# A change to a kernel

A Trainium2 kernel in raw Bass. Each change is traced through the code before it is run; then its result is given, and at the end why.

## The inputs

From the reference program:

~~~python
D_MODEL = 1024
BATCH = 1
SEQ = 256
DEPTH = 1
CHUNK = 64
Q_BLOCK = 128
SB_HEADS = 8
SB_HEAD_DIM = 64
DA_HEADS = 4
DA_HEAD_DIM = 64
SB_WIDTH = SB_HEADS * SB_HEAD_DIM
DA_WIDTH = DA_HEADS * 2 * DA_HEAD_DIM
IN_WIDTH = 3 * SB_WIDTH + 3 * DA_WIDTH
N_BRANCH = 2
ROPE_THETA = 500000.0
ROPE_DIM = DA_HEAD_DIM // 4
D_FF = ((8 * D_MODEL // 3 + 255) // 256) * 256
EPS = 1e-6
NEG_INF = -1e30
DEPTH_2 = 2
N_A = DEPTH_2 // 2
N_B = DEPTH_2 - N_A
RMS_EPS = 1e-6
FOX_HEADS = 16
FOX_HEAD_DIM = D_MODEL // FOX_HEADS
FOX_WIDTH = FOX_HEADS * FOX_HEAD_DIM
MLA_HEADS = 16
MLA_NOPE = 64
MLA_ROPE = 32
MLA_V = 64
KV_RANK = 4 * MLA_V
Q_RANK = 12 * MLA_V
ROPE_THETA_2 = 10000.0
D_FF_2 = ((8 * D_MODEL // 3 + 255) // 256) * 256
_drawn_inputs = setup_inputs
def setup_inputs(seed=0):
    out = dict(first_inputs(seed))
    for name, value in second_inputs(seed + 1).items():
        if name != "x":
            out[name + "_2"] = value
    return out
def setup_inputs(seed=0):
    import zlib
    import numpy as np
    out = dict(_drawn_inputs(seed))
    spreads = {}
    factors = {'g_q': 4.433,
     'g_k': 5.702,
     'lam_q1': 8.0,
     'lam_k2': 2.751,
     'g_sub': 4.644,
     'b_gate': 8.0,
     'g_ffn': 3.568,
     'attn_norm_2': 6.24,
     'ffn_norm_2': 3.477,
     'kv_norm_2': 8.0,
     'ckv_norm_2': 8.0,
     'cq_norm_2': 8.0,
     'final_norm_2': 2.785}
    for name, (base, spread) in spreads.items():
        noise = np.random.default_rng([zlib.crc32(name.encode()), seed]).standard_normal(out[name].shape)
        drawn = base * np.exp(spread * noise) if base else spread * noise
        out[name] = __import__('jax').numpy.asarray(drawn.astype(out[name].dtype))
    for name, factor in factors.items():
        out[name] = (out[name] * factor).astype(out[name].dtype)
    return out
~~~

## The kernel

This version passes the check below. Parts that the changes do not touch are left out, as marked.

~~~python
from contextlib import ExitStack
import numpy as np
import concourse.bass as bass
from concourse import mybir
P = 128
TOK = 256
D = 1024
NC = D // P
DFF = ((8 * D // 3 + 255) // 256) * 256
NG = DFF // 256
SLAB = 1024
SLOTS = 6
# ... lines 13 to 15 left out
HEADS = 16
# ... lines 17 to 19 left out
SB, DA, GATE, BRANCH, WOUT, FFN1 = 0, 12, 24, 40, 48, 56
# ... lines 21 to 28 left out
GAP = UV + 2
# ... lines 30 to 37 left out
V_GQ = 88
V_GK = 89
# ... lines 40 to 43 left out
V_END = V_WF + 128
C_ID = 0
C_ONES = 128
C_PAIR = 256
# ... lines 48 to 55 left out
C_COLS = 2304
C_END = 2307
# ... lines 58 to 64 left out
def trunk(nc, xT_d, slab_d, vec_d, con_d, pos_d, out_d):
    f32, f32r, i32 = mybir.dt.float32, mybir.dt.float32r, mybir.dt.int32
    ALU, ACT = mybir.AluOpType, mybir.ActivationFunctionType
    with ExitStack() as ctx:
        def sb(name, shape, dt=f32):
            return ctx.enter_context(nc.sbuf_tensor(name, shape, dt))
        def sem(name):
            return ctx.enter_context(nc.semaphore(name))
# ... lines 73 to 78 left out
        arena = sb("arena", [P, 10240])
        arena_r = sb("arena_r", [P, 8192], f32r)
        vec = sb("vec", [P, V_END])
        con = sb("con", [P, C_END])
# ... lines 83 to 86 left out
        sq = sb("sq", [P, 2 * TOK])
# ... lines 88 to 93 left out
        soft_s = sb("soft_s", [P, 2, 384])
        soft_p = sb("soft_p", [P, 2, 384])
        soft_t = sb("soft_t", [P, 2, 384])
        tmp = sb("tmp", [P, 6, TOK])
        small = sb("small", [P, 64])
        bank = [ctx.enter_context(nc.psum_tensor(f"bank{i}", [P, 512], f32)) for i in range(8)]
        def span(t, a, n):
            return t[:, a:a + n]
        def chunks(t, a, n):
            return t[:, a:a + n * TOK].rearrange("p (c t) -> p c t", t=TOK)
        sb_q, sb_k = chunks(arena, 0, 4), chunks(arena, 1024, 4)
        sb_v = span(arena, 2048, 1024).rearrange("p (t n) -> p t n", t=2)
        da_q, da_k = chunks(arena, 3072, 4), chunks(arena, 4096, 4)
        da_v = span(arena, 5120, 1024).rearrange("p (t n) -> p t n", t=2)
        gates = chunks(arena, 6144, 16)
        fox_q, fox_k = chunks(arena, 0, 8), chunks(arena, 2048, 8)
        fox_v = span(arena, 4096, 2048).rearrange("p (t n) -> p t n", t=2)
        mla_q, mla_k = chunks(arena, 0, 16), chunks(arena, 4096, 16)
        mla_v = span(arena, 8192, 2048).rearrange("p (t n) -> p t n", t=2)
        eps_v = span(arena, 8192, TOK)
        k_rope = span(arena, 3840, TOK)
        low = chunks(arena, 9216, 4)
# ... lines 116 to 119 left out
        sp_hi, sp_lo = (span(arena_r, at, 1024).rearrange("p (e n) -> p e n", e=2) for at in (4096, 5120))
        tri = span(arena_r, 6144, 2 * P)
        pick = sb("pick", [P, HEADS], f32r)
        decay = span(arena_r, 6144, 384)
        cq_hi, cq_lo = chunks(arena_r, 0, 6), chunks(arena_r, 1536, 6)
        ckv_hi, ckv_lo = chunks(arena_r, 3072, 2), chunks(arena_r, 3584, 2)
        b_hi, b_lo = chunks(arena_r, 4096, 8), chunks(arena_r, 6144, 8)
        mo_hi, mo_lo = b_hi, b_lo
        wf = span(vec, V_WF, 128).rearrange("p (k h) -> p k h", h=HEADS)
        wf_split = sb("wf_split", [P, NC, 32], f32r)
        wf_hi, wf_lo = wf_split[:, :, 0:16], wf_split[:, :, 16:32]
# ... lines 131 to 138 stand in the diff
        in_vec, in_con, in_pos, out_done = (sem(n) for n in ("in_vec", "in_con", "in_pos", "out_done"))
        loaded = [sem(f"loaded{i}") for i in range(SLOTS)]
        hi_made, lo_made, slab_done = sem("hi_made"), sem("lo_made"), sem("slab_done")
        x_ready, ahi_ready, alo_ready = sem("x_ready"), sem("ahi_ready"), sem("alo_ready")
        bhi_ready, blo_ready = sem("bhi_ready"), sem("blo_ready")
        sum_done, r_ready, col_done, col_ready = sem("sum_done"), sem("r_ready"), sem("col_done"), sem("col_ready")
        qk_taken, v_taken = sem("qk_taken"), sem("v_taken")
        z_done, z_log, z_masked, incl_done, a_exp, a_masked, sbo_done, sbo_hi, sbo_lo = (
# ... lines 147 to 154 stand in the diff
            dn_ready, do_hi, do_lo = (
                sem(n) for n in ("ds_done", "ds_taken", "ds_exp", "dp_ready", "dt_done", "dt_taken", "do_done",
                                 "do_taken", "dms_done", "dr_ready", "dn_ready", "do_hi", "do_lo"))
        mix_ready, mhi_ready, mlo_ready = sem("mix_ready"), sem("mhi_ready"), sem("mlo_ready")
        acc_done = sem("acc_done")
        low_taken, gu_taken, gu_scaled, silu_ready, up_taken, ff_made, ffhi_ready, fflo_ready = (
            sem(n) for n in ("low_taken", "gu_taken", "gu_scaled", "silu_ready", "up_taken", "ff_made", "ffhi_ready",
                             "fflo_ready"))
        wf_ready, wfhi_ready, f_done, f_abs, f_log, f_ready, c_done, pick_ready, chi_ready, decay_ready = (
            sem(n) for n in ("wf_ready", "wfhi_ready", "f_done", "f_abs", "f_log", "f_ready", "c_done", "pick_ready",
                             "chi_ready", "decay_ready"))
        s_done, s_taken, p_exp, p_ready, t_done, t_taken, o_done, o_hi, o_lo = (
            sem(n) for n in ("s_done", "s_taken", "p_exp", "p_ready", "t_done", "t_taken", "o_done", "o_hi", "o_lo"))
        epsv_ready, latms_ready, lathi_ready, latlo_ready, latsum_done, latr_ready, latcol_done, latcol_ready = (
            sem(n) for n in ("epsv_ready", "latms_ready", "lathi_ready", "latlo_ready", "latsum_done", "latr_ready", "latcol_done",
                             "latcol_ready"))
        uq_rotated, uq_nope, uk_taken, uv_taken, rope_ready, krope_ready = (
            sem(n) for n in ("uq_rotated", "uq_nope", "uk_taken", "uv_taken", "rope_ready",
                             "krope_ready"))
        uq_rope = [sem(f"uq_rope{i}") for i in range(8)]
        fin_made = sem("fin_made")
        trig_arg, trig_ready = sem("trig_arg"), sem("trig_ready")
        out_ready, fin_squared, fin_added, fin_gained = (sem(n) for n in ("out_ready", "fin_squared", "fin_added", "fin_gained"))
        sq_made, sq_added, sq_first = sem("sq_made"), sem("sq_added"), sem("sq_first")
        silu_scaled = sem("silu_scaled")
        pick_clear, f_raw, f_turned = sem("pick_clear"), sem("f_raw"), sem("f_turned")
        swap_clear, sine_signed = sem("swap_clear"), sem("sine_signed")
        tri_made, pad_clear, sp_high, sp_low = (sem(n) for n in ("tri_made", "pad_clear", "sp_high", "sp_low"))
        dve_step, act_step = sem("dve_step"), sem("act_step")
        def latent(i):
            if i < 6:
                return span(vec, V_CQ + i, 1), cq_hi[:, i, :], cq_lo[:, i, :]
            return span(vec, V_CKV + i - 6, 1), ckv_hi[:, i - 6, :], ckv_lo[:, i - 6, :]
        def lat_bank(i):
            return half((4, 0, 1, 2)[i % 4], 0)
        def gain(m, c):
            return span(vec, V_GAIN + 8 * m + c, 1)
# ... lines 192 to 205 left out
                return bank[3 if 2 * k < MLA_ROWS else 4]
            return bank[6]
        GATE_BANK = (4, 2)
        def branch(s):
# ... lines 210 to 221 stand in the diff
            return (UQ - 3 + 3 * int(step[1]) if step[1] != "0" else G0) + "RAB".index(step[0])
        UQ_STEP = {uq_slab(kind + g): kind + g for g in "0123" for kind in "RAB"}
        def uq_raw(step):
            at = uq_slab("R" + step[1]) % SLOTS
            raw = stage[:, at:at + 3, :].rearrange("p s n -> p (s n)").rearrange("p (h b c) -> p h b c", b=6, c=P)
# ... lines 227 to 237 left out
        def uq_turned(g):
            return [tmp[:, 2 * (g % 2) + i, :] for i in range(2)]
        def add_index(m):
            return 7 * m + (6 if m > 4 else 0)
        outT, gained, squared = chunks(arena, 0, 8), chunks(arena, 2048, 8), chunks(arena, 4096, 8)
# ... lines 243 to 245 left out
        def _(sp):
            for n in range(SLOTS):
                sp.dma_start(stage[:, n, :], slab_d[n]).then_inc(loaded[n], 16)
                if n == 0:
                    sp.dma_start(vec[:, :], vec_d).then_inc(in_vec, 16)
                    for i in range(4):
                        sp.dma_start(xT[:, 2 * i:2 * i + 2, :], xT_d[:, 2 * i:2 * i + 2, :]).then_inc(in_x[i], 16)
                if n == 4:
                    sp.dma_start(con[:, :], con_d).then_inc(in_con, 16)
                    sp.dma_start(pos[:, :], pos_d).then_inc(in_pos, 16)
            def load(n, at):
                m = n - SLOTS
                sp.wait_ge(lo_made, (uq_slab("B" + UQ_STEP[m][1]) if m in UQ_STEP else m) + 1)
                if n == GAP:
                    sp.dma_start(stage[:, n % SLOTS, 0:8], slab_d[at, :, 0:8]).then_inc(loaded[n % SLOTS], 16)
                else:
                    sp.dma_start(stage[:, n % SLOTS, :], slab_d[at]).then_inc(loaded[n % SLOTS], 16)
            def rotary_rows(g):
                sp.wait_ge(uq_rotated, g + 1)
                if g == 3:
                    sp.wait_ge(krope_ready, 16)
                for j in range(4):
                    for rows, t in zip((slice(64, 96), slice(96, 128)), uq_turned(g)):
                        sp.dma_start(mla_q[rows, 4 * g + j, :], t[32 * j:32 * j + 32, :]
                                     ).then_inc(uq_rope[2 * g + j // 2], 16)
            def ffn_loads(base, first=0):
                for n in range(base, base + 5):
                    load(n, n - first)
                with sp.Fori(0, NG - 1) as i:
                    for c, shift in enumerate((1, 1, -2, 0, 0, 0)):
                        n = base + 5 + c
                        sp.wait_ge(lo_made, i * SLOTS + (n + 1 - SLOTS))
                        sp.dma_start(stage[:, n % SLOTS, :],
# ... lines 279 to 298 stand in the diff
            for n in range(FOXO, FFN2):
                load(n, n)
            ffn_loads(FFN2)
            for n in range(FFN2 + 6 * NG, FFN3):
                load(n, n + (0 if n < G0 else 4 if n < UK else -3 if n < GAP else -1))
                if n - UQ in (2, 8, 11, 14):
                    rotary_rows((2, 8, 11, 14).index(n - UQ))
            ffn_loads(FFN3, 1)
            for i, (c, count) in enumerate(OUT_PARTS[:-1]):
                sp.wait_ge(out_ready, i + 1)
                sp.dma_start(out_d[:, c:c + count, :], outT[:, c:c + count, :]).then_inc(out_done, 16)
            sp.wait_ge(out_done, 16 * len(OUT_PARTS))
        @block.tensor
        def _(pe):
            def mm(out, lhsT, rhs, start):
                return nc.tensor.matmul(out, lhsT, rhs, start=start, stop=True, skip_group_check=True)
# ... lines 315 to 358 left out
            def last_rows(n, xs, hi_ready, lo_ready, head=4):
# ... lines 360 to 366 left out
                for c in range(head):
# ... lines 368 to 370 left out
                for c in range(head):
# ... lines 372 to 374 left out
                for c in range(head):
                    ended(c, mm(acc(c), w_hi[:, s1, c * P:c * P + P], x_lo, False))
                for c in range(head, NC):
# ... lines 378 to 386 left out
            def norm_cols(source, ready, count, out, done):
                pe.wait_ge(ready, count)
                for t in range(2):
                    last = mm(out[:, t:t + 1], source[0:1, t * P:(t + 1) * P], con[0:1, C_ONES:C_ONES + 1], True)
                last.then_inc(done, 1)
            def qkv_slab(J, c, n, m):
                slot = n % SLOTS
                if c < 4:
                    if J:
                        pe.wait_ge(qk_taken, 4 * J + c - 3)
# ... lines 397 to 399 left out
                    elif J != 4 or c != 1:
                        column_slab(n, slot, qk_half(J, c))
                    return
                pe.wait_ge(lo_made, n + 1)
# ... lines 404 to 410 stand in the diff
                        x = (slice(None), 4 * (c - 4) + k, slice(t * P, t * P + P))
                        last = by_tokens(w_hi[:, slot, w], w_lo[:, slot, w], half(V_BANK, t), a_hi[x], a_lo[x],
                                         c == 4 and k == 0 and t == 0)
                last.then_inc(slab_done, 1)
            def sb_scores(c):
                pe.wait_ge(qk_taken, 8)
# ... lines 417 to 438 left out
            def pair_values(v, c, out, done):
                at = [(v[:, :, (2 * c + e) * 64:(2 * c + e + 1) * 64], out[64 * e:64 * e + 64, :]) for e in range(2)]
                for e, (w, o) in enumerate(at):
                    mm(o[:, 0:TOK], w[:, 0, :], soft_t[:, e, 0:256], True)
                for e, (w, o) in enumerate(at):
                    mm(o[:, P:TOK], w[:, 1, :], soft_t[:, e, 256:384], False).then_inc(done, 1)
            def sb_values(c):
                pe.wait_ge(v_taken, 2)
                pe.wait_ge(a_masked, 2 * c + 2)
# ... lines 448 to 460 stand in the diff
                    pe.wait_ge(ds_taken, h)
                for e in range(2):
                    r = slice(64 * e, 64 * e + 64)
                    mm(bank[6 + e][:, 0:128], da_q[r, h, 0:P], da_k[r, h, 0:P], True)
# ... lines 465 to 470 left out
            def da_turn(h):
# ... lines 472 to 474 left out
                turn(soft_p[:, 0, :], bank[0]).then_inc(dt_done, 1)
# ... lines 476 to 483 left out
            def da_out_sum(h):
                pe.wait_ge(do_taken, h + 1)
                mm(half(1, 0), ones, sq[:, 0:TOK], True).then_inc(dms_done, 1)
            TILES = ((slice(0, 128), slice(0, P), slice(0, P)), (slice(128, 384), slice(P, TOK), slice(0, TOK)))
            def fox_scores(k):
                pe.wait_ge(qk_taken, 16 + 2 * (k + 1))
# ... lines 490 to 514 left out
            def turned(g):
# ... lines 516 to 518 left out
                turn(soft_p[:, g % 2, :], bank[7]).then_inc(t_done, 1)
# ... lines 520 to 621 left out
            for c in range(16):
# ... lines 623 to 625 left out
                else:
                    pe.wait_ge(qk_taken, 16)
# ... lines 628 to 631 left out
            for s in range(8):
# ... lines 633 to 636 left out
                if s == 1:
                    pe.wait_ge(ds_taken, 4)
# ... lines 639 to 784 left out
        def _(act):
            steps = [0]
            def chain(ins):
                steps[0] += 1
                ins.then_inc(act_step, 1)
                act.wait_ge(act_step, steps[0])
# ... lines 791 to 793 left out
            def next_hi(n):
                m = n + SLOTS
                if m < NSLAB:
# ... lines 797 to 804 left out
                    else:
                        cols = (slice(None), m % SLOTS, slice(0, 8 if m == GAP else SLAB))
                        hi, raw = w_hi[cols], stage[cols]
                    nc.scalar.activation(hi, raw, ACT.Copy).then_inc(hi_made, 1)
            def inverse_rms(out, sums, count):
                chain(nc.scalar.activation(out, sums, ACT.Ln, scale=1.0 / count, bias=eps[0:out.shape[0], :]))
                return nc.scalar.activation(out, out, ACT.Exp, scale=-0.5)
# ... lines 812 to 817 left out
            def square(x, index):
                if index >= 2:
                    act.wait_ge(sq_added, index - 1)
                nc.scalar.activation(sq[:, (index % 2) * TOK:(index % 2 + 1) * TOK], x, ACT.Square
                                     ).then_inc(sq_made, 1)
            def squares(m, chunks_):
                for c in chunks_:
                    if c == 0:
                        nc.scalar.activation(sumsq[:, :], xT[:, c, :], ACT.Square).then_inc(sq_first, 1)
                    else:
                        square(xT[:, c, :], add_index(m) + c - 1)
            def norm_start(m):
                for c in range(NC):
                    act.wait_ge(x_ready, 8 * (m - 1) + c + 1)
                    nc.scalar.activation(a_hi[:, c, :], xT[:, c, :], ACT.Copy, scale=gain(m, c)
                                         ).then_inc(ahi_ready, 1)
                    squares(m, (c,))
            def norm_end(m):
                act.wait_ge(sum_done, m + 1)
                inverse_rms(rB[:, :], half(7, 0), D).then_inc(r_ready, 1)
            def v_out(J, v, n):
# ... lines 839 to 841 left out
                for t in range(2):
                    last = nc.scalar.activation(v[:, t, j * TOK:(j + 1) * TOK], half(V_BANK, t), ACT.Copy,
                                                scale=r_col[:, t:t + 1])
                last.then_inc(v_taken, 1)
            def latent_split(i):
# ... lines 847 to 850 left out
                if i in (0, 6):
                    nc.scalar.activation(sumsq[:, :], raw, ACT.Square).then_inc(sq_first, 1)
                else:
                    square(raw, add_index(5) - 6 + (i - 1 if i < 6 else 5))
                nc.scalar.activation(hi, raw, ACT.Copy, scale=g).then_inc(lathi_ready, 1)
            def sb_log(c):
                for e in range(2):
                    act.wait_ge(z_done, 2 * c + e + 1)
                    t = soft_s[:, e, :]
                    chain(nc.scalar.activation(t, bank[6 + e][:, 0:384], ACT.Abs))
                    log1p_exp(t, -1.0).then_inc(z_log, 1)
            def sb_high(c):
                for e in range(2):
# ... lines 864 to 866 left out
                    nc.scalar.activation(sp_hi[:, e, 0:384], soft_p[:, e, :], ACT.Copy).then_inc(sp_high, 1)
            def sb_exp(c):
                for e in range(2):
                    act.wait_ge(incl_done, 2 * c + e + 1)
                    nc.scalar.activation(soft_t[:, e, :], bank[6 + e][:, 0:384], ACT.Exp).then_inc(a_exp, 1)
            def sb_out(c):
                act.wait_ge(sbo_done, 2 * c + 2)
                nc.scalar.activation(oa_hi[:, c, :], half(5, 0), ACT.Copy).then_inc(sbo_hi, 1)
            def da_exp(h):
                act.wait_ge(ds_taken, h + 1)
# ... lines 877 to 883 stand in the diff
                act.wait_ge(dt_done, h + 1)
                nc.scalar.activation(soft_t[:, h % 2, :], bank[0][:, 0:384], ACT.Copy).then_inc(dt_taken, 1)
            def da_squares(h):
                act.wait_ge(do_done, h + 1)
                nc.scalar.activation(o_raw[:, h % 2, :], half(5, 0), ACT.Copy)
                nc.scalar.activation(sq[:, 0:TOK], half(5, 0), ACT.Square).then_inc(do_taken, 1)
# ... lines 890 to 896 stand in the diff
                nc.scalar.activation(ob_hi[:, h, :], tmp[:, 5, :], ACT.Copy).then_inc(do_hi, 1)
            def exps(g):
                act.wait_ge(s_taken, g + 1)
                for t, cols in enumerate((slice(0, 128), slice(128, 384))):
                    i = 2 * (g % 2) + t
                    last = nc.scalar.activation(soft_p[:, g % 2, cols], soft_s[:, g % 2, cols], ACT.Exp,
                                                scale=0.125 if g < HEADS else rq_col[:, t:t + 1],
                                                bias=s_neg[:, i:i + 1], accum_out=s_sum[:, i:i + 1])
# ... lines 905 to 911 left out
            def attend(n):
                for at, steps_ in ((SB_AT, {3: sb_out, 2: sb_exp, 0: sb_log}),
                                   (DA_AT, {5: da_out, 4: da_out_norm, 3: da_squares, 2: da_turned, 0: da_exp})):
                    for lag, step in steps_.items():
                        if n - lag in at:
                            step(at[n - lag])
# ... lines 918 to 949 left out
            def silu(q, p, scaled, count):
                act.wait_ge(scaled, count)
                nc.scalar.activation(tmp[:, 2 + p, :], tmp[:, p, :], ACT.Silu).then_inc(silu_ready, 1)
            def ff_high(q, p):
                act.wait_ge(ff_made, q + 1)
                nc.scalar.activation(ff_hi[:, p, :], tmp[:, 4 + p, :], ACT.Copy).then_inc(ffhi_ready, 1)
# ... lines 956 to 958 left out
            def ffn_first(f, base):
                q = 22 * f
                for c in range(5):
                    n = base + c
                    if c == 1:
                        norm_end(2 * f + 1)
                        nc.scalar.preload_act_table_set("silu_and_others")
                        if f == 0:
                            act.wait_ge(trig_arg, 1)
                            nc.scalar.activation(q_cos[:, :], soft_s[:, 0, 0:TOK], ACT.Sin).then_inc(trig_ready, 1)
                            nc.scalar.activation(q_sin[:, :], soft_s[:, 1, 0:TOK], ACT.Sin).then_inc(trig_ready, 1)
# ... lines 970 to 1009 left out
            for c in range(NC):
                if c % 2 == 0:
                    act.wait_ge(in_x[c // 2], 16)
                nc.scalar.activation(a_hi[:, c, :], xT[:, c, :], ACT.Copy, scale=gain(0, c)).then_inc(ahi_ready, 1)
# ... lines 1014 to 1017 left out
            for n in range(DA):
                if n == 0:
                    act.wait_ge(in_con, 16)
                    norm_end(0)
# ... lines 1022 to 1043 stand in the diff
                    nc.scalar.activation(lam_exp, lam_sum, ACT.Exp).then_inc(lamx_ready, 1)
                if n - 1 in SB_AT:
                    sb_high(SB_AT[n - 1])
                if n % 6 == 5:
                    v_out(n // 6, da_v, n)
                next_hi(n)
                attend(n)
            def gates_out(c):
                act.wait_ge(g_scaled, c + 2)
                x = gates[:, c:c + 2, :]
                chain(log1p_exp(x, -1.0))
                nc.scalar.activation(x, x, ACT.Exp, scale=-1.0).then_inc(g_ready, 2)
# ... lines 1056 to 1069 stand in the diff
                attend(BRANCH + s)
                next_hi(BRANCH + s)
                j, side = branch(s)
                if side:
                    act.wait_ge(mix_ready, j + 1)
# ... lines 1075 to 1105 left out
            for i in range(9):
                n = DQ + i
                if i < 4:
                    for c in (2 * i, 2 * i + 1):
                        nc.scalar.activation(b_hi[:, c, :], xT[:, c, :], ACT.Copy, scale=gain(7, c)
# ... lines 1111 to 1161 left out
            for c in range(NC):
                act.wait_ge(x_ready, 8 * 5 + c + 1)
                nc.scalar.activation(squared[:, c, :], xT[:, c, :], ACT.Square).then_inc(fin_squared, 1)
                for i in {5: (0,), 7: (6, 7)}.get(c, ()):
                    nc.scalar.activation(gained[:, i, :], xT[:, i, :], ACT.Copy, scale=gain(6, i)).then_inc(fin_made, 1)
# ... lines 1167 to 1171 left out
        def _(dve):
            steps = [0]
            def chain(ins):
                steps[0] += 1
                ins.then_inc(dve_step, 1)
                dve.wait_ge(dve_step, steps[0])
            def times(out, a, b):
                return nc.vector.tensor_tensor(out, a, b, ALU.mult)
# ... lines 1180 to 1186 left out
            def next_lo(n):
                m = n + SLOTS - LAG
                if m < NSLAB:
# ... lines 1190 to 1193 left out
                    else:
                        cols = (slice(None), m % SLOTS, slice(0, 8 if m == GAP else SLAB))
# ... lines 1196 to 1217 left out
            def column(count, at):
                dve.wait_ge(col_done, count)
                nc.vector.tensor_copy(r_col[:, :], at).then_inc(col_ready, 1)
            def qk_out(J, c, n):
# ... lines 1222 to 1227 left out
                if c < 2 and J < 2:
                    nc.vector.scalar_tensor_tensor(q[:, chunk, :], src, 0.125, rB[:, :], ALU.mult, ALU.mult
                                                   ).then_inc(qk_taken, 1)
                else:
                    times((q, k)[of][:, chunk, :], src, rB[:, :]).then_inc(qk_taken, 1)
            def sb_softplus(c):
                for e in range(2):
                    dve.wait_ge(z_log, 2 * c + e + 1)
                    chain(nc.vector.scalar_tensor_tensor(soft_p[:, e, :], bank[6 + e][:, 0:384], 0.0,
                                                         soft_s[:, e, :], ALU.max, ALU.add))
                    own = soft_p[:, e, :].rearrange("p (b t) -> p b t", t=P)[:, 0:3:2, :]
                    below = con[:, C_TRI:C_TRI + P].unsqueeze(1).to_broadcast([P, 2, P])
                    nc.vector.scalar_tensor_tensor(own, below, 1.0, own, ALU.add, ALU.mult).then_inc(z_masked, 1)
                for e in range(2):
                    dve.wait_ge(sp_high, 2 * c + e + 1)
                    minus_hi(sp_lo[:, e, 0:384], soft_p[:, e, :], sp_hi[:, e, 0:384]).then_inc(sp_low, 1)
# ... lines 1244 to 1246 left out
            def masked_max(i, b, mask, s, cols):
                return nc.vector.tensor_tensor_reduce(
                    out=s[:, cols], in0=b[:, cols], in1=con[:, mask + cols.start:mask + cols.stop], scale=1.0,
                    scalar=-3.0e38, op0=ALU.add, op1=ALU.max, accum_out=s_max[:, i:i + 1])
            TILES = (slice(0, 128), slice(128, 384))
            def da_max(h):
                dve.wait_ge(ds_done, h + 1)
                if h:
                    dve.wait_ge(ds_exp, h)
                for e in range(2):
# ... lines 1257 to 1263 stand in the diff
                nc.vector.tensor_scalar(s_inv[:, 4:6], s_inv[:, 2:4], neg_lam, None, ALU.mult)
                for t, cols in enumerate(TILES):
                    last = nc.vector.tensor_scalar(soft_p[:, 0, cols], soft_p[:, 0, cols], s_inv[:, t:t + 1], None,
                                                   ALU.mult)
                chain(last)
                for t, cols in enumerate(TILES):
                    last = nc.vector.scalar_tensor_tensor(soft_p[:, 0, cols], soft_p[:, 1, cols],
                                                          s_inv[:, 4 + t:5 + t], soft_p[:, 0, cols], ALU.mult,
                                                          ALU.add)
                last.then_inc(dp_ready, 1)
            def da_out(h):
# ... lines 1275 to 1277 left out
                nc.vector.scalar_tensor_tensor(tmp[:, 5, :], o_raw[:, h % 2, :], g_sub, tmp[:, 4, :], ALU.mult, ALU.mult
                                               ).then_inc(dn_ready, 1)
            def da_out_low(h):
                dve.wait_ge(do_hi, h + 1)
                minus_hi(ob_lo[:, h, :], tmp[:, 5, :], ob_hi[:, h, :]).then_inc(do_lo, 1)
            def maxima(g):
# ... lines 1284 to 1287 left out
                for t, cols in enumerate(TILES):
                    last = masked_max(i + t, soft_bank(g), C_MCAUSAL, soft_s[:, g % 2, :], cols)
                chain(last)
                if g < HEADS:
                    nc.vector.tensor_scalar(s_neg[:, i:i + 2], s_max[:, i:i + 2], -0.125, None, ALU.mult
                                            ).then_inc(s_taken, 1)
                else:
                    times(s_neg[:, i:i + 2], s_max[:, i:i + 2], rq_neg).then_inc(s_taken, 1)
            def probs(g):
                i = 2 * (g % 2)
                dve.wait_ge(p_exp, g + 1)
                chain(nc.vector.reciprocal(s_inv[:, i:i + 2], s_sum[:, i:i + 2]))
                for t, cols in enumerate(TILES):
                    last = nc.vector.tensor_scalar(soft_p[:, g % 2, cols], soft_p[:, g % 2, cols],
                                                   s_inv[:, i + t:i + t + 1], None, ALU.mult)
# ... lines 1303 to 1307 left out
            def attend_first(n):
                for at, step, lag in ((SB_AT, sb_softplus, 1), (DA_AT, da_out_low, 6)):
                    if n - lag in at:
                        step(at[n - lag])
# ... lines 1312 to 1315 left out
            def attend(n):
                for at, step, lag in ((SB_AT, sb_out, 3), (DA_AT, da_out, 5), (DA_AT, da_probs, 1), (DA_AT, da_max, 0)):
# ... lines 1318 to 1350 left out
            def gate(q, p, lows):
                both_halves(tmp[:, p, :], 4 + 2 * p, p, lows + 1).then_inc(gu_taken, 1)
                dve.wait_ge(gu_taken, q + 1)
                times(tmp[:, p, :], tmp[:, p, :], rB[:, :]).then_inc(gu_scaled, 1)
            def plain_gate(n, q):
                dve.wait_ge(slab_done, n + 1)
                times(tmp[:, 0, :], half(4, 0), rB[:, :]).then_inc(gu_taken, 1)
            def silu_out(q, p):
                dve.wait_ge(silu_ready, q + 1)
                times(tmp[:, p, :], tmp[:, 2 + p, :], rB[:, :]).then_inc(silu_scaled, 1)
            def up(q, p, lows, ups):
                both_halves(tmp[:, 4 + p, :], 5 + 2 * p, 2 + p, lows + 2).then_inc(up_taken, 1)
                dve.wait_ge(up_taken, ups + 1)
                dve.wait_ge(silu_scaled, q + 1)
                times(tmp[:, 4 + p, :], tmp[:, 4 + p, :], tmp[:, p, :]).then_inc(ff_made, 1)
# ... lines 1366 to 1370 left out
            def ff_low(q, p):
                dve.wait_ge(ffhi_ready, q + 1)
                minus_hi(ff_lo[:, p, :], tmp[:, 4 + p, :], ff_hi[:, p, :]).then_inc(fflo_ready, 1)
# ... lines 1374 to 1422 left out
            for e in range(2):
                q, k = (span(vec, V_LAM + 128 * e + 64 * i, 64) for i in range(2))
                last = nc.vector.tensor_tensor_reduce(out=forget[:, 0:64] if e else tmp[:, 4, 0:64], in0=q, in1=k, scale=1.0,
                                                      scalar=0.0, op0=ALU.mult, op1=ALU.add,
                                                      accum_out=lam_sum[:, e:e + 1])
            last.then_inc(lam_ready, 1)
            nc.vector.tensor_scalar(g_sub, span(vec, V_GSUB, 1), 1.0 - LAMBDA_INIT, None, ALU.mult)
            for n in range(DA):
# ... lines 1431 to 1439 left out
            minus_hi(wf_lo, wf, wf_hi).then_inc(wf_ready, 1)
            sign, sine = small[:, 6:7], con[:, C_SIN:C_SIN + TOK]
            nc.vector.tensor_tensor_reduce(out=tmp[:, 4, 0:P], in0=con[:, C_ROT:C_ROT + P], in1=con[:, C_NEG:C_NEG + P],
                                           scale=1.0, scalar=0.0, op0=ALU.mult, op1=ALU.add, accum_out=sign
# ... lines 1444 to 1474 stand in the diff
            for c in range(16):
# ... lines 1476 to 1485 stand in the diff
                times(gates[:, c, :], half(GATE_BANK[c % 2], 0), rB[:, :]).then_inc(g_taken, 1)
                dve.wait_ge(g_taken, c + 1)
                nc.vector.tensor_scalar(gates[:, c, :], gates[:, c, :], span(vec, V_BGATE + c, 1), -87.0, ALU.add,
                                        ALU.max).then_inc(g_scaled, 1)
# ... lines 1490 to 1494 left out
            for s in range(8):
                n, (j, side) = BRANCH + s, branch(s)
# ... lines 1497 to 1500 left out
                gated = gates[:, 8 * side + 2 * j:8 * side + 2 * j + 2, :]
                dve.wait_ge(g_ready, 8 * side + 2 * j + 2)
                dve.wait_ge(slab_done, n + 1)
                times(gated, bank[branch_bank(s)][:, :].rearrange("p (c t) -> p c t", t=TOK), gated
                      ).then_inc(branch_taken, 1)
                if side:
# ... lines 1507 to 1512 left out
            ang, turns, arg, cos_arg = soft_p[:, 0, 0:TOK], soft_p[:, 1, 0:TOK], soft_s[:, 1, 0:TOK], soft_s[:, 0, 0:TOK]
            for r in (0, 64):
                last = nc.vector.tensor_copy(inv_freq[r:r + 64, :], con[64:128, C_COLS + 1:C_COLS + 2])
            chain(nc.vector.tensor_copy(arg, pos[:, :]))
            chain(nc.vector.tensor_scalar(ang, arg, inv_freq, None, ALU.mult))
            chain(nc.vector.tensor_scalar(turns, ang, 0.15915494309189535, 12582912.0, ALU.mult, ALU.add))
            chain(nc.vector.tensor_scalar(turns, turns, -12582912.0, None, ALU.add))
            for part in TWO_PI:
                chain(nc.vector.scalar_tensor_tensor(ang, turns, -part, ang, ALU.mult, ALU.add))
            chain(minus_abs(cos_arg, ang))
# ... lines 1523 to 1527 left out
            for n in range(FOX, FOXO):
# ... lines 1529 to 1535 left out
                if n == FOX + 4:
                    dve.wait_ge(f_raw, 1)
                    column(2, bank[7][:, 0:2])
                    times(tmp[0:32, 0, :], bank[7][0:32, TOK:2 * TOK], rB[0:32, :]).then_inc(f_turned, 1)
# ... lines 1540 to 1571 left out
            for i in range(9):
# ... lines 1573 to 1588 left out
                if i == 8:
# ... lines 1590 to 1593 left out
                    for r, of, at, op in ((slice(64, 96), q_cos, q_sin, ALU.add), (slice(96, 128), q_sin, q_cos, ALU.subtract)):
# ... lines 1595 to 1597 left out
                        times(k_rope[r, :], k_rope[r, :], rB[r, :]).then_inc(rope_ready, 1)
# ... lines 1599 to 1609 left out
            def uq_rope_out(g):
# ... lines 1611 to 1616 left out
                times(sin_rows, uq_bank(f"R{g}"), q_sin[:, :]).then_inc(uq_rotated, 1)
# ... lines 1618 to 1626 left out
            nc.vector.tensor_scalar(rq_col, bank[7][:, 258:260], 96.0 ** -0.5, None, ALU.mult)
            nc.vector.tensor_scalar(rq_neg, bank[7][:, 258:260], -96.0 ** -0.5, None, ALU.mult)
# ... lines 1629 to 1643 left out
            for c in range(NC):
# ... lines 1645 to 1647 left out
                if c == 5:
                    add_squares(2, sq[:, 0:TOK])
            for c in range(1, 6):
                dve.wait_ge(x_ready, 8 * 5 + c + 1)
                nc.vector.tensor_scalar(gained[:, c, :], xT[:, c, :], gain(6, c), None, ALU.mult).then_inc(fin_gained, 1)
# ... lines 1653 to 1655 left out
            for c, count in OUT_PARTS:
                times(outT[:, c:c + count, :], gained[:, c:c + count, :],
                      rB[:, :].unsqueeze(1).to_broadcast([P, count, TOK])).then_inc(out_ready, 1)
        @block.gpsimd
        def _(pool):
# ... lines 1661 to 1664 left out
            def add_squares(start, count, first):
                pool.wait_ge(sq_first, first)
                for i in range(start, start + count):
                    pool.wait_ge(sq_made, i + 1)
                    if i:
                        pool.wait_ge(sq_added, i)
                    nc.gpsimd.tensor_tensor(sumsq[:, :], sumsq[:, :], sq[:, (i % 2) * TOK:(i % 2 + 1) * TOK],
# ... lines 1672 to 1677 stand in the diff
                for e in range(2):
                    pool.wait_ge(a_exp, 2 * c + e + 1)
                    below(soft_t[:, e, :]).then_inc(a_masked, 1)
            for m in range(1, 5):
# ... lines 1682 to 1693 left out
def _constants():
    con = np.zeros((P, C_END), np.float32)
    p, f = np.arange(P)[:, None], np.arange(P)[None, :]
    con[:, C_ID:C_ID + P] = p == f
    con[:, C_ONES:C_ONES + P] = 1
    con[:, C_PAIR:C_PAIR + P] = p // 64 == f // 64
    half = ROPE_DIM // 2
    for m in range(P):
        if m % 64 < half:
            con[m + half, C_ROT + m] = -1
        elif m % 64 < ROPE_DIM:
            con[m - half, C_ROT + m] = 1
    con[:, C_TRI:C_TRI + P] = -1.0 * (p >= f)
    con[:, C_NEG:C_NEG + P] = -1
    con[:, C_TRIF:C_TRIF + P] = -8.0 * (p <= f)
    con[:, C_TRIF + P:C_TRIF + TOK] = -8
    for at, seen in ((C_MCHUNK, f // 64 <= p // 64), (C_MCAUSAL, f <= p)):
        for b in (0, 2):
            con[:, at + b * P:at + (b + 1) * P] = np.where(seen, 0, -1e30)
    inv = np.float32(500000.0) ** (-np.arange(0, ROPE_DIM, 2, dtype=np.float32) / np.float32(ROPE_DIM))
    ang = (np.arange(TOK, dtype=np.float32)[None, :] * inv[:, None]).astype(np.float32)
    con[:, C_COS:C_COS + TOK] = 1
    for m in range(P):
        if m % 64 < ROPE_DIM:
            con[m, C_COS:C_COS + TOK] = np.cos(ang[m % half])
            con[m, C_SIN:C_SIN + TOK] = np.sin(ang[m % half])
    con[:, C_COLS] = EPS
    inv = np.float32(10000.0) ** (-np.arange(0, 16, dtype=np.float32) * np.float32(2.0) / np.float32(32))
    con[64:, C_COLS + 1] = np.tile(inv, 4)
    con[64:, C_COLS + 2] = np.repeat([1, 1, -1, 1], 16)
    return con
def _slabs(a):
    def blocks(w, k, n):
        return w.reshape(k, P, n).transpose(1, 0, 2).reshape(P, k * n)
    def cols(w, n0):
        return blocks(w[:, n0:n0 + P], 8, P)
    def qkv(w, at, width, j):
        q, k, v = at + 256 * j, at + width + 256 * j, at + 2 * width + 256 * j
# ... lines 1732 to 1740 left out
    for at in (0, 1536):
# ... lines 1742 to 1796 left out
~~~

## The check

Each version is built for the chip and then run in the instruction-level simulator with its race detector on. The run must end, and the outputs must be finite and agree with the reference within bounds. A version can fail by a data race, a semaphore race, a deadlock, NaN or inf, wrong values, a read of memory that it has not written, or a refusal by the build. The simulator fills memory that was never written with NaN and refuses most reads of bytes that still belong to an earlier tile.

## Change 1, to the kernel above

~~~diff
--- before.py
+++ after.py
@@ -131,8 +131,9 @@
         ident = span(con, C_ID, P)
         ones = span(con, C_ONES, P)
         eps = span(con, C_COLS, 1)
-        lam_sum, lam_exp, neg_lam, g_sub, neg_b = (small[:, 0:2], small[:, 2:4], small[:, 4:5], small[:, 5:6],
-                                                   small[:, 48:64])
+        lam_sum, lam_exp, neg_lam, g_sub, q_scale = (small[:, 0:2], small[:, 2:4], small[:, 4:5], small[:, 5:6],
+                                                     small[:, 48:64])
+        g_swapped, eps_64 = small[:, 44:46], small[:, 46:47]
         inv_freq, rq_col, rq_neg = small[:, 7:8], small[:, 40:42], small[:, 42:44]
         s_max, s_neg, s_sum, s_inv = small[:, 8:16], small[:, 16:24], small[:, 24:32], small[:, 32:40]
         in_x = [sem(f"in_x{i}") for i in range(4)]
@@ -147,8 +148,9 @@
             sem(n) for n in ("z_done", "z_log", "z_masked", "incl_done", "a_exp", "a_masked",
                              "sbo_done", "sbo_hi", "sbo_lo"))
         g_taken, g_scaled, g_ready, branch_taken = (sem(n) for n in ("g_taken", "g_scaled", "g_ready", "branch_taken"))
-        pair_sq, pair_sum, pair_r, pair_n, pair_ready = (
-            sem(n) for n in ("pair_sq", "pair_sum", "pair_r", "pair_n", "pair_ready"))
+        pair_sq, pair_sum, k_factor, q_factor, k_normed, pair_ready, eps_made, g_clear, g_in = (
+            sem(n) for n in ("pair_sq", "pair_sum", "k_factor", "q_factor", "k_normed", "pair_ready", "eps_made",
+                             "g_clear", "g_in"))
         rot_done = [sem(f"rot_done{i}") for i in range(2)]
         lam_ready, lamx_ready, lamc_ready = sem("lam_ready"), sem("lamx_ready"), sem("lamc_ready")
         ds_done, ds_taken, ds_exp, dp_ready, dt_done, dt_taken, do_done, do_taken, dms_done, dr_ready, \
@@ -210,12 +212,13 @@
             return s % 4, s // 4
         def branch_bank(s):
             return 4 + s // 4 + 2 * (s % 2)
-        def da_pair(p):
-            return span(arena, (3072, 4096)[p % 2] + 2 * TOK * (p // 2), 2 * TOK)
-        def pair_bank(p):
-            return bank[3 if p < 2 else 0]
-        def da_swapped(p):
-            return tmp[:, 2 * (p % 2):2 * (p % 2) + 2, :]
+        def da_pair(side, j):
+            return span(arena, (3072, 4096)[side] + 2 * TOK * j, 2 * TOK)
+        PAIR_SUMS = ((1, 0), (0, 0), (1, 1), (0, 1))
+        def pair_bank(side, j):
+            return bank[(1, 0)[side] if j else 3]
+        def da_swapped(side):
+            return tmp[:, 2 * side:2 * side + 2, :]
         def kv_banks(e):
             return ((0, 1), (2, 4), (0, 1), (2, 5))[e]
         def uq_slab(step):
@@ -279,20 +282,28 @@
                                      slab_d[bass.ds(i * SLOTS + (n + shift - first), 1)].rearrange("a p n -> p (a n)")
                                      ).then_inc(loaded[n % SLOTS], 16)
                 load(base + 6 * NG - 1, base + 6 * NG - 1 - first)
-            def swap_halves(p):
-                sp.wait_ge(pair_n, p + 1)
-                if p == 0:
+            def swap_halves(side, j):
+                if side:
+                    sp.wait_ge(k_normed, j + 1)
+                else:
+                    sp.wait_ge(qk_taken, 16 if j else 12)
+                if j == 0:
                     sp.wait_ge(swap_clear, 1)
-                if p >= 2:
-                    sp.wait_ge(pair_ready, p - 1)
-                x = da_pair(p).rearrange("p (c t) -> p c t", t=TOK)
+                else:
+                    sp.wait_ge(pair_ready, 2)
+                x = da_pair(side, j).rearrange("p (c t) -> p c t", t=TOK)
                 for head in (0, 64):
                     for to, at in ((head, head + 8), (head + 8, head)):
-                        sp.dma_start(da_swapped(p)[to:to + 8, :, :], x[at:at + 8, :, :]).then_inc(rot_done[p % 2], 16)
+                        sp.dma_start(da_swapped(side)[to:to + 8, :, :], x[at:at + 8, :, :]).then_inc(rot_done[side], 16)
             for n in range(SLOTS, FFN1):
                 load(n, n)
-                if n - GATE in (6, 8, 11, 12):
-                    swap_halves((6, 8, 11, 12).index(n - GATE))
+                if n == SLOTS + 2:
+                    sp.wait_ge(g_clear, 1)
+                    for head in (0, 64):
+                        for to, at in ((head, head + 8), (head + 8, head)):
+                            sp.dma_start(g_swapped[to:to + 8, :], vec_d[at:at + 8, V_GQ:V_GQ + 2]).then_inc(g_in, 16)
+                if n - GATE in (3, 6, 9, 11):
+                    swap_halves(*((0, 0), (1, 0), (0, 1), (1, 1))[(3, 6, 9, 11).index(n - GATE)])
             ffn_loads(FFN1)
             for n in range(FOX, FOXO):
                 load(n, n + {1: 1, 2: -1}.get((n - FOX) % 6, 0))
@@ -404,7 +415,7 @@
                 if J and c == 4:
                     pe.wait_ge(v_taken, J)
                 if J == 3 and c == 4:
-                    pe.wait_ge(pair_r, 2)
+                    pe.wait_ge(q_factor, 1)
                 for k in range(4):
                     w = slice(k * TOK, (k + 1) * TOK)
                     for t in range(2):
@@ -448,13 +459,20 @@
                 if c:
                     pe.wait_ge(sbo_lo, c)
                 pair_values(sb_v, c, half(5, 0), sbo_done)
-            def da_norm_sum(p):
-                pe.wait_ge(pair_sq, p + 1)
-                if p:
-                    pe.wait_ge(pair_r, p)
-                if p == 0:
+            def da_norm_sum(i):
+                side, j = PAIR_SUMS[i]
+                pe.wait_ge(pair_sq, i + 1)
+                if i == 0:
                     pe.wait_ge(v_taken, 3)
-                mm(pair_bank(p)[:, :], con[:, C_PAIR:C_PAIR + P], sq[:, :], True).then_inc(pair_sum, 1)
+                if side:
+                    mm(pair_bank(side, j)[:, :], con[:, C_PAIR:C_PAIR + P], sq[:, :], True).then_inc(pair_sum, 1)
+                    return
+                pe.wait_ge(k_factor, j + 1)
+                for c in range(2):
+                    for t in range(2):
+                        last = mm(pair_bank(side, j)[:, 4 * c + t:4 * c + t + 3:2], sq[:, c * TOK + t * P:c * TOK + t * P + P],
+                                  con[:, C_PAIR:C_PAIR + P:64], True)
+                last.then_inc(pair_sum, 1)
             def da_scores(h):
                 pe.wait_ge(pair_ready, 2 * (h // 2) + 2)
                 if h:
@@ -877,7 +895,8 @@
                 for e in range(2):
                     for t, cols in enumerate((slice(0, 128), slice(128, 384))):
                         i = 2 * e + t
-                        last = nc.scalar.activation(soft_p[:, e, cols], soft_s[:, e, cols], ACT.Exp, scale=0.125,
+                        last = nc.scalar.activation(soft_p[:, e, cols], soft_s[:, e, cols], ACT.Exp,
+                                                    scale=q_scale[:, 4 * h + i:4 * h + i + 1],
                                                     bias=s_neg[:, i:i + 1], accum_out=s_sum[:, i:i + 1])
                 last.then_inc(ds_exp, 1)
             def da_turned(h):
@@ -890,7 +909,7 @@
             def da_out_norm(h):
                 act.wait_ge(dms_done, h + 1)
                 if h == 0:
-                    act.wait_ge(pair_n, 4)
+                    act.wait_ge(k_normed, 2)
                 inverse_rms(tmp[:, 4, :], half(1, 0), P).then_inc(dr_ready, 1)
             def da_out(h):
                 act.wait_ge(dn_ready, h + 1)
@@ -1022,22 +1041,29 @@
                 if n % 6 == 5:
                     v_out(n // 6, sb_v, n)
                 next_hi(n)
-            def pair_factor(p):
-                act.wait_ge(pair_sum, p + 1)
-                if p:
-                    act.wait_ge(pair_n, p)
-                inverse_rms(tmp[:, 4:6, :].rearrange("p c t -> p (c t)"), pair_bank(p)[:, :], 64).then_inc(pair_r, 1)
-            def pair_squares(p):
-                act.wait_ge(qk_taken, 12 if p < 2 else 16)
-                nc.scalar.activation(sq[:, :], da_pair(p), ACT.Square).then_inc(pair_sq, 1)
+            def pair_squares(i):
+                side, j = PAIR_SUMS[i]
+                act.wait_ge(qk_taken, 16 if j else 12)
+                nc.scalar.activation(sq[:, :], da_pair(side, j), ACT.Square).then_inc(pair_sq, 1)
+            def keys_factor(j):
+                act.wait_ge(pair_sum, 2 * j + 1)
+                if j:
+                    act.wait_ge(k_normed, j)
+                inverse_rms(tmp[:, 4:6, :].rearrange("p c t -> p (c t)"), pair_bank(1, j)[:, :], 64).then_inc(k_factor, 1)
+            def queries_factor(j):
+                act.wait_ge(pair_sum, 2 * j + 2)
+                act.wait_ge(eps_made, 1)
+                out = q_scale[:, 8 * j:8 * j + 8]
+                chain(nc.scalar.activation(out, pair_bank(0, j)[:, 0:8], ACT.Ln, bias=eps_64))
+                nc.scalar.activation(out, out, ACT.Exp, scale=-0.5).then_inc(q_factor, 1)
             for n in range(DA, GATE):
                 if n == DA + 6:
                     pair_squares(0)
                 if n == DA + 7:
-                    pair_factor(0)
+                    keys_factor(0)
                     pair_squares(1)
                 if n == DA + 9:
-                    pair_factor(1)
+                    queries_factor(0)
                 if n == DA:
                     nc.scalar.activation(tri, con[:, C_TRI:C_TRI + 2 * P], ACT.Copy).then_inc(tri_made, 1)
                     act.wait_ge(lam_ready, 1)
@@ -1056,14 +1082,14 @@
             for c in range(16):
                 n = GATE + c
                 if c == 1:
-                    pair_factor(2)
+                    keys_factor(1)
                 if c < 2:
                     pair_squares(2 + c)
                 if c and c % 2 == 0:
                     gates_out(c - 2)
                 next_hi(n)
-                if c == 1:
-                    pair_factor(3)
+                if c == 2:
+                    queries_factor(1)
                 attend(n)
             gates_out(14)
             for s in range(8):
@@ -1257,7 +1283,9 @@
                     for t, cols in enumerate(TILES):
                         last = masked_max(2 * e + t, bank[6 + e], C_MCHUNK, soft_s[:, e, :], cols)
                 chain(last)
-                nc.vector.tensor_scalar(s_neg[:, 0:4], s_max[:, 0:4], -0.125, None, ALU.mult).then_inc(ds_taken, 1)
+                dve.wait_ge(q_factor, h // 2 + 1)
+                nc.vector.scalar_tensor_tensor(s_neg[:, 0:4], s_max[:, 0:4], -1.0, q_scale[:, 4 * h:4 * h + 4],
+                                               ALU.mult, ALU.mult).then_inc(ds_taken, 1)
             def da_probs(h):
                 dve.wait_ge(ds_exp, h + 1)
                 chain(nc.vector.reciprocal(s_inv[:, 0:4], s_sum[:, 0:4]))
@@ -1444,31 +1472,39 @@
                                            ).then_inc(sine_signed, 1)
             dve.wait_ge(sine_signed, 1)
             nc.vector.tensor_scalar(sine, sine, sign, None, ALU.mult).then_inc(sine_signed, 1)
-            def normed_pair(p):
-                x = da_pair(p)
-                dve.wait_ge(pair_r, p + 1)
-                nc.vector.scalar_tensor_tensor(x, x, span(vec, V_GQ + p % 2, 1),
-                                               tmp[:, 4:6, :].rearrange("p c t -> p (c t)"), ALU.mult, ALU.mult
-                                               ).then_inc(pair_n, 1)
-            def rotated_pair(p):
-                x, r = da_pair(p).rearrange("p (c t) -> p c t", t=TOK), da_swapped(p)
+            nc.vector.tensor_scalar(eps_64, eps, 64.0, None, ALU.mult).then_inc(eps_made, 1)
+            def normed_keys(j):
+                x = da_pair(1, j)
+                dve.wait_ge(k_factor, j + 1)
+                nc.vector.scalar_tensor_tensor(x, x, span(vec, V_GK, 1), tmp[:, 4:6, :].rearrange("p c t -> p (c t)"),
+                                               ALU.mult, ALU.mult).then_inc(k_normed, 1)
+            def rotated(side, j):
+                x, r = da_pair(side, j).rearrange("p (c t) -> p c t", t=TOK), da_swapped(side)
                 sin, cos = (con[:, at:at + TOK].unsqueeze(1).to_broadcast([P, 2, TOK]) for at in (C_SIN, C_COS))
-                dve.wait_ge(rot_done[p % 2], 64 * (p // 2 + 1))
+                dve.wait_ge(rot_done[side], 64 * (j + 1))
                 dve.wait_ge(sine_signed, 2)
-                times(r, r, sin)
-                chain(times(x, x, cos))
+                if side:
+                    times(r, r, sin)
+                    chain(times(x, x, cos))
+                else:
+                    dve.wait_ge(pair_sq, 2 * j + 2)
+                    dve.wait_ge(g_in, 64)
+                    nc.vector.scalar_tensor_tensor(r, r, g_swapped[:, 0:1], sin, ALU.mult, ALU.mult)
+                    chain(nc.vector.scalar_tensor_tensor(x, x, span(vec, V_GQ, 1), cos, ALU.mult, ALU.mult))
                 nc.vector.tensor_tensor(x, x, r, ALU.add).then_inc(pair_ready, 1)
             for n in range(DA, GATE):
                 if n == DA + 10:
-                    rotated_pair(0)
+                    rotated(0, 0)
+                if n == DA + 11:
+                    rotated(1, 0)
                 attend_first(n)
                 if n == DA:
                     dve.wait_ge(lamx_ready, 1)
                     chain(nc.vector.tensor_tensor(neg_lam, lam_exp[:, 1:2], lam_exp[:, 0:1], ALU.subtract))
                     chain(nc.vector.tensor_scalar(neg_lam, neg_lam, -LAMBDA_INIT, None, ALU.add))
                 next_lo(n)
-                if n in (DA + 8, DA + 10):
-                    normed_pair((n - DA - 8) // 2)
+                if n == DA + 8:
+                    normed_keys(0)
                 if n % 6 < 4:
                     qk_out(n // 6, n % 6, n)
                 attend(n)
@@ -1476,10 +1512,10 @@
                 n = GATE + c
                 attend_first(n)
                 next_lo(n)
-                if c in (0, 3, 6):
-                    rotated_pair(1 + c // 3)
-                if c in (1, 2):
-                    normed_pair(c + 1)
+                if c == 1:
+                    normed_keys(1)
+                if c in (3, 5):
+                    rotated(int(c == 5), 1)
                 if c == 2:
                     da_probs(0)
                 dve.wait_ge(slab_done, n + 1)
@@ -1672,6 +1708,7 @@
                                             ALU.add).then_inc(sq_added, 1)
             add_squares(0, 7, 1)
             nc.gpsimd.memset(tmp[:, 0:4, :], 0.0).then_inc(swap_clear, 1)
+            nc.gpsimd.memset(g_swapped, 0.0).then_inc(g_clear, 1)
             for part in (sp_hi, sp_lo):
                 nc.gpsimd.memset(part[:, :, 384:512].bitcast(f32), 0.0).then_inc(pad_clear, 1)
             for c in range(4):
~~~

### Trace

1. The diff, hunk by hunk.
- `neg_b` becomes `q_scale` at small 48:64; `g_swapped` is 44:46, `eps_64` 46:47.
- Semaphores: `pair_r`, `pair_n` go; `k_factor`, `q_factor`, `k_normed`, `eps_made`, `g_clear`, `g_in` come.
- Helpers are indexed by (side, j). Sums run in order keys 0, queries 0, keys 1, queries 1, in banks 3, 3, 0, 1.
- SP: earlier swaps at GATE+3, 6, 9, 11, and a small load into `g_swapped`.
- PE: the V guard uses `q_factor`; `da_norm_sum` has a per-token form for queries.
- ACT: `da_exp` scale, `keys_factor`, `queries_factor`, `da_out_norm` wait.
- DVE: `da_max`, `eps_64`, `normed_keys`, `rotated`, new positions. Pool: one memset.

2. Columns of `small`. Printed ranges are 0:8, 8:40, 40:42, 42:44, then 44:46, 46:47, 48:64: disjoint. No printed line outside the first hunk uses `neg_b`. Uses of the removed `pair_r` and `pair_n` are replaced in `qkv_slab` and `da_out_norm`.

3. Do the query matmuls fill what is read? `pair_bank(side, j)[:, 4 * c + t:4 * c + t + 3:2]` gives columns 4c+t and 4c+t+2. For (c,t) = (0,0): 0,2; (0,1): 1,3; (1,0): 4,6; (1,1): 5,7. All of 0:8 is written before `pair_bank(0, j)[:, 0:8]` is read. lhsT is `sq` [128,128], rhs is columns 0 and 64 of C_PAIR, [128,2], so out is [128 tokens, 2]. Column 0 of C_PAIR selects rows 0 to 63, column 64 the rest. Each matmul starts its own group; as the Trainium skill's PSUM page states, a start clears bits and not data, and nothing accumulates here, so earlier columns survive.

4. Indexing into `q_scale`: 8j + 4c + 2e + t with head h = 2j + c is 4h + (2e + t). `da_exp` reads `4 * h + i` with `i = 2 * e + t`. They agree. Scores put queries on partitions, tile t = 0 in columns 0:128 and t = 1 in 128:384, so a per-partition scale is the right axis.

5. Values. Old factor: 0.125·(sum/64 + eps)^-1/2 = (sum + 64·eps)^-1/2. New: Ln(sum + `eps_64`), then Exp at -0.5. Equal. `s_neg` = -max·q_scale matches the scale in the exponent, and the scale is positive, so the maximum is preserved. The masked -1e30 still underflows to 0 under the exponential.

6. Rotation with the gain: r[to] = x[at], `g_swapped[to]` = g[at] by the same pairs (head, head+8), so r·g_swapped·sin is the rotated gained value; x·g·cos is the other half. Column 0 of the two loaded is V_GQ. Rows not loaded were cleared by the memset, and tmp 0:4 too, so no NaN is met. The DMA waits `g_clear` 1; DVE waits `g_in` 64 = 4·16, all four transfers.

7. Can SP stall for ever at n = 8 on `g_clear`? Pool reaches that memset after `add_squares(0, 7, 1)`, which needs only the first-norm squares of ACT. `norm_end(0)` at n = 0 already needs that sum. The wait is met independently of slab 8.

8. SP against DVE at DA+10 = 22. `rotated(0, 0)` needs the swap after load 27, which needs `lo_made` 22. LAG is not printed. The old code needed load 30, `lo_made` 25, at the same DVE point, where next_lo(21) has given 28-LAG; its passing implies LAG ≤ 3. So 25 ≥ 22 holds. For `rotated(1, 0)` at DA+11: 29-LAG ≥ 26 against load 30's 25. For c = 3: next_lo(27) gives at least 31 against load 33's 28. For c = 5: at least 33 against load 35's 30. The other waits: `qk_taken` 12 comes at slab 15, 16 at slab 21; `k_normed` 1 at DA+8, 2 at c = 1; `pair_ready` 2 at DA+11. No cycle.

9. Raw queries are now read by two parties before DVE overwrites them: SP's swap DMA and ACT's square. `rotated` waits `rot_done[side]` 64(j+1) for the first and `pair_sq` 2j+2 for the second. Queries j stand at i = 2j+1, so count 2j+2 is exact. Keys are overwritten in `normed_keys` after `k_factor`, which follows `pair_sum`, which follows the square; their swap follows `k_normed`.

10. The swapped buffer tmp[:, 2·side:…] is reused at j = 1 only after `pair_ready` 2, which covers both rotations. `rot_done` cannot mix rounds, since j = 1 transfers start only after the j = 0 wait was passed.

11. `sq` reuse. pair_squares(1) follows keys_factor(0), which waits `pair_sum` 1. pair_squares(2) follows queries_factor(0), `pair_sum` 2. pair_squares(3) follows keys_factor(1), `pair_sum` 3. Next writer is `da_squares(0)` in `attend`. Could it run before queries_factor(1), now at c = 2? Its lag is 3, and DVE's own schedule puts `da_probs(0)` at c = 2 with normal lag 1, so the first DA_AT is GATE or GATE+1 and the squares fall at c ≥ 3. After `pair_sum` 4.

12. Banks. Bank 3: keys 0 is read by ACT before PE's `k_factor` 1 wait, then queries 0; V at J = 3 waits `q_factor` 1, after the chained Ln has read it. Bank 0: keys 1 is written after `pair_sq` 3, itself after `qk_taken` 16; `da_turn(0)` reuses bank 0 after da_probs(0), behind normed_keys(1) on DVE, which waited `k_factor` 2. The dropped `pair_r` 2 wait protected bank 3, not bank 0.

13. Bank 1 is the new place. It is written after `pair_sq` 4, so after all q and k were taken. The printed next user is `da_out_sum`, waiting `do_taken`, after ACT's chained Ln at c = 2. `qk_half` and the rest of the PE gate loop are left out; the printed gate, branch and attention banks are 4, 2, 4 to 7, 5, 0. No conflicting access is printed.

14. Same-engine hazards. `q_scale` is written by ACT's Exp, then used by ACT as a pointer scale; the ScalarE/VectorE stale-operand warning of the Trainium skill's VectorE page applies. `da_exp` waits `ds_taken`, issued after DVE waited `q_factor` h//2+1, so Exp has completed. `eps_64` goes through `eps_made`. The final add in `rotated` follows a chained second product on DVE's in-order queue, the first product having been issued ahead of it and finishing earlier in that FIFO.

15. tmp 4:6: keys_factor(1) waits `k_normed` 1; `da_out_norm` waits `k_normed` 2. Queries no longer use it. Operands: the scalar_tensor_tensor forms have two SBUF tensors and [P,1] scalars at partition 0, or in `da_max` the immediate -1.0; Pool touches SBUF only.

16. Weighing. No fault follows from the printed lines. The riskiest new access is the overwrite of raw queries in `rotated(0, j)`, closed by `dve.wait_ge(pair_sq, 2 * j + 2)` with the `rot_done` wait; the remaining doubt is bank 1 in unprinted PE lines. The forecast is a pass.

Verdict before the run: it passes the check (chance of passing: 83 in 100).

### Result

The version passed the check.

## Why change 1 passed

A near version failed with a data race:

~~~text
PsumBankConflict: PSUM bank conflict (core 0): PE WRITE(bank0) and the earlier Activation READ(bank0) both use PSUM bank 0, partitions 0-31, and nothing orders them: the earlier instruction is Activation instruction #124 and engine PE is only synchronized with Activation instructions through #119.
Prior Instruction I-5949 : ACT Activation wait:S[eps_made]>=1 out=[dt.float32@small_set+56:[[64, 128], [1, 8]]] in=[dt.float32@bank0_set:[[512, 128], [1, 8]], dt.float32@small_set+46:[[64, 128], [1, 1]], 1, 0] func=ActivationFunctionType.Ln  update:S[act_step]++1
[cut]
~~~

From that version to this one:

~~~diff
--- before.py
+++ after.py
@@ -216,6 +216,6 @@
             return span(arena, (3072, 4096)[side] + 2 * TOK * j, 2 * TOK)
         PAIR_SUMS = ((1, 0), (0, 0), (1, 1), (0, 1))
-        def pair_bank(j):
-            return bank[0 if j else 3]
+        def pair_bank(side, j):
+            return bank[(1, 0)[side] if j else 3]
         def da_swapped(side):
             return tmp[:, 2 * side:2 * side + 2, :]
@@ -466,10 +466,10 @@
                     pe.wait_ge(v_taken, 3)
                 if side:
-                    mm(pair_bank(j)[:, :], con[:, C_PAIR:C_PAIR + P], sq[:, :], True).then_inc(pair_sum, 1)
+                    mm(pair_bank(side, j)[:, :], con[:, C_PAIR:C_PAIR + P], sq[:, :], True).then_inc(pair_sum, 1)
                     return
                 pe.wait_ge(k_factor, j + 1)
                 for c in range(2):
                     for t in range(2):
-                        last = mm(pair_bank(j)[:, 4 * c + t:4 * c + t + 3:2], sq[:, c * TOK + t * P:c * TOK + t * P + P],
+                        last = mm(pair_bank(side, j)[:, 4 * c + t:4 * c + t + 3:2], sq[:, c * TOK + t * P:c * TOK + t * P + P],
                                   con[:, C_PAIR:C_PAIR + P:64], True)
                 last.then_inc(pair_sum, 1)
@@ -1050,10 +1050,10 @@
                 if j:
                     act.wait_ge(k_normed, j)
-                inverse_rms(tmp[:, 4:6, :].rearrange("p c t -> p (c t)"), pair_bank(j)[:, :], 64).then_inc(k_factor, 1)
+                inverse_rms(tmp[:, 4:6, :].rearrange("p c t -> p (c t)"), pair_bank(1, j)[:, :], 64).then_inc(k_factor, 1)
             def queries_factor(j):
                 act.wait_ge(pair_sum, 2 * j + 2)
                 act.wait_ge(eps_made, 1)
                 out = q_scale[:, 8 * j:8 * j + 8]
-                chain(nc.scalar.activation(out, pair_bank(j)[:, 0:8], ACT.Ln, bias=eps_64))
+                chain(nc.scalar.activation(out, pair_bank(0, j)[:, 0:8], ACT.Ln, bias=eps_64))
                 nc.scalar.activation(out, out, ACT.Exp, scale=-0.5).then_inc(q_factor, 1)
             for n in range(DA, GATE):
~~~

The weak point is where the second query sum lands. `return bank[(1, 0)[side] if j else 3]` puts side 0, j = 1 in bank 1. PE's printed next write there is `da_out_sum`, behind `pe.wait_ge(do_taken, h + 1)`. `do_taken` comes from `da_squares` on Activation, issued after `queries_factor(1)`, whose chained Ln has finished by then.

The near version used `bank[0 if j else 3]`. Its message names an Activation Ln that waits `eps_made`, reads 8 columns of bank 0 and writes `small_set+56`. That is `q_scale` 8:16, so `queries_factor(1)` at c = 2. PE is synchronized with Activation only through #119; the Ln is #124. The PE writer is cut from the message; likely it is `da_turn(0)`, whose waits are left out.

Keys 1 may stay in bank 0: `normed_keys(1)` waits for `k_factor` 2 on DVE at c = 1, before `da_probs(0)` at c = 2. No printed DVE step between those two waits for `q_factor` 2, which follows the queries' Ln.

The rule, from the message and the PSUM page of the Trainium skill: two engines' accesses to one bank and quadrant must be ordered, reads included.

The trace in hindsight. The forecast was right. Step 13 decided it: bank 1's printed next writer is `da_out_sum`, behind `do_taken`, after the Ln. Step 12 closed bank 0 for the keys by the same kind of chain, but did not ask why the queries could not share that bank. Steps 12 and 13 rested partly on left-out PE lines (the waits of `da_turn`, and `qk_half`), step 8 on an unprinted LAG inferred as at most 3, and step 11 on an unprinted `DA_AT`. The pass settles the doubt over bank 1 for the simulator's run; the chip was not run.

To carry over. When a small matmul result is moved into a PSUM bank that another phase reuses, find the bank's next PE writer and check that its wait follows the last read by the other engine, not merely an earlier instruction of that engine.
